# A change to a kernel

A Trainium2 kernel in raw Bass. Each change is traced through the code before it is run; then its result is given, and at the end why.

## The inputs

From the reference program:

~~~python
D_MODEL = 1024
BATCH = 1
SEQ = 512
DEPTH = 2
DEC_BATCH = 1
DEC_SEQ = 64
PAST_LEN = 128
CHUNK = 64
N_PAR_LAYERS = (DEPTH + 1) // 2
N_GM_LAYERS = DEPTH // 2
POOL_WINDOWS = (2, 4, 8, 16)
POOL_GROUPS = 4
POOL_GROUP_DIM = D_MODEL // 8
POOL_WIDTH = POOL_GROUPS * POOL_GROUP_DIM
POOL_STATE = max(POOL_WINDOWS) - 1
N_HEADS = 8
HEAD_DIM = D_MODEL // 16
N_KV_HEADS = 4
Q_PER_KV = N_HEADS // N_KV_HEADS
ATT_WIDTH = N_HEADS * HEAD_DIM
N_IDX_HEADS = 8
IDX_DIM = 64
TOPK_MAX = 256
Q_BLOCK = 128
ROPE_THETA = 500000.0
MIX_WIDTH = POOL_WIDTH + ATT_WIDTH
GM_CHUNK = 128
GM_HALF = D_MODEL
GM_GROUPS = 8
GM_GROUP_DIM = GM_HALF // GM_GROUPS
N_EXPERT_GROUPS = 4
EXPERTS_PER_GROUP = 8
N_EXPERTS = N_EXPERT_GROUPS * EXPERTS_PER_GROUP
TOPK_IN_GROUP = 2
D_EXPERT = D_MODEL // 4
MOE_BLOCK = 128
RMS_EPS = 1e-6
LN_EPS = 1e-5
kernel_name = "hybrid_pool_dsa_gmlp_hmoe_stream_step"
~~~

The reference program's inputs, by name, type and shape:

~~~text
x_prompt: float32 [1, 512, 1024]
x_sample: float32 [1, 64, 1024]
cache_k: float32 [1, 1, 128, 4, 64]
cache_v: float32 [1, 1, 128, 4, 64]
cache_idx_k: float32 [1, 1, 128, 64]
state_pool: float32 [1, 1, 15, 512]
norm_mix: float32 [2, 1024]
norm_ffn: float32 [2, 1024]
norm_final: float32 [1024]
par_w_in: float32 [1, 1024, 2120]
par_pool_w: float32 [1, 4, 128, 128]
par_pool_scale: float32 [1, 512]
par_w_out: float32 [1, 1024, 1024]
gm_w_in: float32 [1, 1024, 2048]
gm_ln_g: float32 [1, 1024]
gm_ln_b: float32 [1, 1024]
gm_ws: float32 [1, 8, 128, 128]
gm_bs: float32 [1, 8, 128]
gm_w_out: float32 [1, 1024, 1024]
moe_router_group: float32 [2, 1024, 4]
moe_router_expert: float32 [2, 1024, 32]
moe_w_gate: float32 [2, 32, 1024, 256]
moe_w_up: float32 [2, 32, 1024, 256]
moe_w_down: float32 [2, 32, 256, 1024]
~~~

## The kernel

This version passes the check below. Parts that the changes do not touch are left out, as marked.

~~~python
from contextlib import ExitStack
import numpy as np
import concourse.bass as bass
from concourse import mybir
F32 = mybir.dt.float32
F32R = mybir.dt.float32r
BF16 = mybir.dt.bfloat16
I32 = mybir.dt.int32
U32 = mybir.dt.uint32
ALU = mybir.AluOpType
ACT = mybir.ActivationFunctionType
AX = mybir.AxisListType
P = 128
D = 1024
C = D // P
# ... lines 16 to 18 left out
ROWS = [P] * (TP // P) + [TS]
T0 = [P * j for j in range(len(ROWS))]
NT = len(ROWS)
# ... lines 22 to 29 left out
NE, EG, NGRP = 32, 8, 4
FE = 256
BLK = 64
PAIRS = NE * BLK // P
MAIN = NE * BLK
NOV = 18
NPB = PAIRS + 1 + NOV // 2 + 1
STEPS = PAIRS + 1
# ... lines 38 to 40 left out
OVB = (NE + 2) * BLK
BIG = 1.0 * 2 ** 14
OOB = 1 << 15
# ... lines 44 to 52 left out
ROUND = 1.5 * 2.0 ** 29
CON = {}
_at = 0
for _name, _w in [("ident", P), ("cos", NT * 8), ("sin", NT * 8), ("tri", P), ("upper", P), ("ones", P),
                  ("iota", P), ("egrp", NE), ("base", NE), ("pick", NE), ("over", NE), ("iotak", NE), ("kept", NE), ("rcnt", NG * 16),
                  ("parts", 4 * NT)]:
# ... lines 59 to 61 left out
def constants():
# ... lines 63 to 78 left out
    put("iota", r)
    put("egrp", e // EG)
    put("base", e * BLK)
    put("pick", np.where(e < 6, -2.0, 0.01 * (e // 2)))
    put("over", (NE + e % 2 - 1) * BLK - e * BLK + BIG)
# ... lines 84 to 86 left out
    parts = np.zeros((P, 2, NT, 2), np.float32)
    for j in range(NT):
        for k in range(2):
            parts[:, 0, j, k], parts[:, 1, j, k] = 2 * T0[j] - OOB, 2 * r + k
    put("parts", parts.reshape(P, -1))
    return con
def build(nc, a, out):
    es = ExitStack()
    with es:
        sb = lambda name, shape, dt=F32: es.enter_context(nc.sbuf_tensor(name, shape, dt))
        sem = lambda name: es.enter_context(nc.semaphore(name))
        ps = [es.enter_context(nc.psum_tensor(f"bank{i}", [P, 512], F32)) for i in range(8)]
# ... lines 99 to 113 left out
        cbf = sb("cbf", [P, 2, P], BF16)
# ... lines 115 to 118 left out
        tab = sb("tab", [P, NPB, 2], I32)
        m8 = sb("m8", [P, 8])
        gates = sb("gates", [P, NT, 2])
        gix = sb("gix", [P, 2], I32)
        six = sb("six", [P, 2], I32)
        order_ = sb("order", [P, NE], I32)
        ovf = sb("ovf", [P, NOV + 2], I32)
        def c_(name, n=None):
            lo, hi = CON[name]
            v = con[:, lo:hi]
            return v.rearrange("p (a b) -> p a b", a=n) if n else v
        ident, cos, sin = c_("ident"), c_("cos", NT), c_("sin", NT)
# ... lines 131 to 142 left out
        assert at[0] <= 8192
# ... lines 144 to 150 left out
        assert at[0] <= 24576
# ... lines 152 to 179 left out
        xT = mid[:, 2048:4096].rearrange("p (b c n) -> p b c n", b=2, c=C)
# ... lines 181 to 185 left out
        hTf = ring[:, 0:C * T].rearrange("p (c t) -> p c t", c=C)
        rounded = lambda name, shape, at: nc.alloc_sbuf_tensor_at(name, shape, F32R, offset=at)
        hTl = rounded("hT_low", [P, C, T], ring_at)
        hTh = rounded("hT_high", [P, C, T], hT_at)
        dwl = rounded("dw_low", [P, 2, C, 512], dw_at)
        high = [rounded(f"dw_high{i}", [P, C, 512], ring_at + 4 * lo) for i, lo in enumerate((4608, 8704))] * 3
        gTh = rounded("gated_high", [P, C, T], ring_at + 4 * 12800)
        gTl = rounded("gated_low", [P, C, T], ring_at + 4 * 17408)
        rq = mid[:, 2048:6144]
        rat = [0]
        def rcut(n, k=None):
# ... lines 197 to 214 stand in the diff
        most = rcut(2).unsqueeze(2)
        ret = rcut(2 * PAIRS).rearrange("p (h i) -> p h i", h=2)
        exc = rcut(NE)
        dlt = rcut(NE)
        slt = rcut(NT * NE, NT)
        slo = [rcut(NT * NE, NT) for _ in range(2)]
        slf = rcut(NT * 2, NT)
# ... lines 222 to 230 stand in the diff
        slhi = rcut(2 * 2 * NT).bitcast(I32).rearrange("p (h a) -> p h a", h=2)
        lim = lem[:, 0, 0:NE]
        mine, moved = lem[:, 1, 0:PAIRS], lem[:, 1, PAIRS:2 * PAIRS]
        now, had, gap = lem[:, 2, 0:1], lem[:, 2, 1:2], lem[:, 2, 2:3]
        shift, step_ = lem[:, 2, 4:6], lem[:, 3, 0:NE]
        colv = lem[:, 4, 0:PAIRS]
        by_half = lambda w: w.rearrange("p (i h) -> p h i", h=2)
        assert rat[0] <= 4096
        s_con, s_small, s_xl = sem("con_loaded"), sem("small_loaded"), [sem(f"x_loaded{j}") for j in range(NT)]
        s_cache, s_gain, s_wr = sem("cache_loaded"), sem("gain_loaded"), sem("router_loaded")
        s_dw, s_dwf = [sem(f"dense_loaded{b}") for b in range(2)], sem("dense_used")
# ... lines 242 to 260 left out
        s_lz, s_lg, s_m, s_cnt, s_slot = sem("logits_zeroed"), sem("logits"), sem("choices"), sem("counts"), sem("slots")
        s_dc, s_bf = sem("vector_chain"), sem("bf16_consts")
        s_ovf, s_nrm4 = sem("overflow_table"), sem("gate_exp_in")
        s_ge, s_gat = sem("gate_exp"), sem("gates")
        s_tab, s_tabc = sem("slots_inverted"), sem("slot_tab_written")
# ... lines 266 to 270 left out
        s_lg3, s_lgc, s_root4, s_xt1 = (sem("logits_of_three_tiles"), sem("three_tiles_logits_copied"), sem("last_root"),
# ... lines 272 to 281 left out
        s_xt, s_xte, s_gud = sem("x_turned"), sem("xT_copied"), sem("gate_up_done")
# ... lines 283 to 288 left out
        o_wgu, o_wd, o_xg, o_t, o_te, o_gu = ([sem(f"ov_{n}{l}") for l in L2] for n in
                                              ("gate_up_loaded", "down_loaded", "gathered", "turned", "xT", "gate_up"))
# ... lines 291 to 302 left out
        UNIT = {t: n for n, t in enumerate(t for t in tasks if t[0] not in ("turn", "index"))}
# ... lines 304 to 308 left out
        logit_bank = (ps[6], ps[4])
# ... lines 310 to 317 left out
        def _(sp):
# ... lines 319 to 344 left out
            def weights(w, l, e, dst, signal):
                sp.dma_start(dst, a[w][l, bass.ds(e, 1)].rearrange("e (p c) n -> p (e c) n", c=C)).then_inc(signal, 16)
# ... lines 347 to 350 left out
            def downs(l, es_, dst, signal):
                for k in range(2):
                    sp.dma_start(dst[:, k], a["moe_w_down"][l, bass.ds(es_[k], 1)]
                                 .rearrange("e (p c) n -> p (e c) n", c=2)).then_inc(signal, 16)
            def store_rows(n, l, tiles=range(NT)):
                for j in tiles:
                    sp.wait_ge(s_h, NT * n + j + 1)
                    sp.dma_start(h_rows[l][T0[j]:T0[j] + ROWS[j], :], row(n, j)[0:ROWS[j], :]).then_inc(s_hst[j % 2], 16)
            def experts(l):
# ... lines 360 to 382 left out
                npairs = sp.value_load(ovf[0:1, NOV + 1:NOV + 2], min_val=0, max_val=NOV // 2)
                with sp.If(npairs > 0):
                    with sp.Fori(0, npairs) as m:
                        sp.wait_ge(o_d[l], m + 1)
                        es_ = [sp.value_load(ovf[0:1, bass.ds(2 * m + k, 1)], min_val=0, max_val=NE - 1) for k in range(2)]
                        for k, e in enumerate(es_):
                            weights("moe_w_gate", l, e, wgu[0][:, k, 0], o_wga[l])
                        for k, e in enumerate(es_):
                            weights("moe_w_up", l, e, wgu[0][:, k, 1], o_wgu[l])
                        for k, e in enumerate(es_):
# ... lines 393 to 431 left out
            downs(0, (4, 5), wdn[2], s_wd[2])
            sp.wait_ge(s_rope, 2 * NT)
            for o, lo, w in ((2, OK_, 256), (3, OV, 256), (4, OKI, 64)):
                dst = out[o][0, 0] if o == 4 else out[o][0, 0].rearrange("t h d -> t (h d)")
                sp.dma_start(dst.rearrange("(j p) n -> p j n", p=P), R[:, 0:4, lo:lo + w]).then_inc(s_kvo, 16)
                dst = out[o + 4][0, 0] if o == 4 else out[o + 4][0, 0].rearrange("t h d -> t (h d)")
                sp.dma_start(dst, R[0:TS, 4, lo:lo + w]).then_inc(s_kvo, 16)
            store_rows(1, 0, range(0, 3))
            sp.wait_ge(s_pv, NU)
            downs(0, (2, 3), wdn[1], s_wd[1])
            store_rows(1, 0, range(3, 4))
# ... lines 443 to 450 stand in the diff
                sp.wait_ge(s_xg[b], 16)
            third_pair(0, 0)
            load_gain(2)
            experts(0)
            combine(0)
            dense(8)
            for b in range(2):
                sp.dma_start(*((lng, a["gm_ln_g"][0].partition_broadcast(P)) if b else
                               (lnb, a["gm_ln_b"][0].partition_broadcast(P)))).then_inc(s_gml, 16)
            sp.dma_start(wsr, a["gm_ws"][0].rearrange("g t s -> t g s")).then_inc(s_gml, 16)
            load_router(1)
# ... lines 462 to 464 left out
            sp.dma_start(gbT, a["gm_bs"][0].partition_broadcast(P)).then_inc(s_gbt, 16)
            dense(10)
            sp.wait_ge(s_ln, NT)
            sp.dma_start(out[10][0, 0], v[0:TS, 4, :]).then_inc(s_gvo, 16)
            dense(11)
            dense(12)
            gate_ups(1, (0, 1), 0, (0,))
            downs(1, (4, 5), wdn[2], s_wd[2])
            third_pair(1, 1)
            gate_ups(1, (0, 1), 0, (1,))
            store_rows(3, 1, range(0, 3))
# ... lines 476 to 483 stand in the diff
            third_pair(1, 0)
            downs(1, (2, 3), wdn[1], s_wd[1])
            load_gain(4)
            experts(1)
            combine(1)
            for j in range(NT):
                sp.wait_ge(s_h, 4 * NT + j + 1)
                dst = out[0][0, T0[j]:T0[j] + P, :] if j < 4 else out[1][0]
                sp.dma_start(dst, row(4, j)[0:ROWS[j], :]).then_inc(s_hst[j % 2], 16)
            sp.wait_ge(s_hst[0], 16 * 9)
            sp.wait_ge(s_hst[1], 16 * 6)
# ... lines 495 to 497 left out
        def _(pool):
            done = [0]
            def link(ins):
                done[0] += 1
                ins.then_inc(s_pc, 1)
                pool.wait_ge(s_pc, done[0])
# ... lines 504 to 513 left out
            for g in range(NG):
# ... lines 515 to 521 left out
                pool.tensor_tensor(dst[:, XP0:XP0 + 16], src[:, XP0:XP0 + 16], c_("rcnt", NG)[:, g, :], ALU.mult)
# ... lines 523 to 526 left out
            def carry(signal, to, before):
                pool.wait_ge(signal, before)
                pool.tensor_tensor(cell[:, to:to + 1], cell[:, 4:5], cell[:, 5:6], ALU.add).then_inc(signal, 1)
            def gather(l, n, b, signal):
                pool.indirect_dma_start(xg[:, b, :], None, h_rows[l], bass.IndirectOffsetOnAxis(ap=tab[:, n, 0:1], axis=0),
                                        bounds_check=T - 1, oob_is_err=False).then_inc(signal, 16)
            def scatter(l, i, b):
                pool.wait_ge(s_yea, i + 1 + STEPS * l)
                pool.wait_ge(s_yed, i + 1 + STEPS * l)
                pool.indirect_dma_start(y_rows[l], bass.IndirectOffsetOnAxis(ap=tab[:, COLUMN[i], 1:2], axis=0), yb[:, b, :], None,
                                        bounds_check=2 * T - 1, oob_is_err=False).then_inc(s_sc[b], 16)
            def weights_low(q):
                for k in range(2):
                    pool.wait_ge(s_hi, 2 * (q - 7) + k + 1)
                    part = dw[:, q % 2, 4 * k:4 * k + 4, :]
                    pool.tensor_tensor(dwl[:, q % 2, 4 * k:4 * k + 4, :], part, high[q - 7][:, 4 * k:4 * k + 4, :].bitcast(F32),
                                       ALU.subtract).then_inc(s_lo, 1)
            def hT_low(j, written, before):
                pool.wait_ge(written, before + j + 1)
# ... lines 546 to 552 stand in the diff
                pool.wait_ge(s_rt4, 2 * (l + 1))
                for b in range(2):
                    gather(l, b, b, s_xg[b])
                pool.wait_ge(s_tabk, l + 1)
                for i in range(STEPS):
                    b = i % 2
                    if i + 2 <= STEPS:
                        pool.wait_ge(s_xt, i + 1 + STEPS * l)
                        if i + 2 < STEPS:
                            gather(l, COLUMN[i + 2], b, s_xg[b])
                        else:
                            gather(l, STEPS, b, o_xg[l])
                    scatter(l, i, b)
                pool.wait_ge(s_ovf, l + 1)
                npairs = pool.value_load(ovf[0:1, NOV + 1:NOV + 2], min_val=0, max_val=NOV // 2)
                with pool.If(npairs > 0):
# ... lines 569 to 571 left out
                    with pool.Fori(0, npairs) as m:
                        pool.wait_ge(o_t[l], m + 1)
                        carry(o_cry[l], 2 * l + 1, 7 * m + 1)
                        pool.tensor_copy(gix[:, :], tab[:, bass.ds(m + STEPS + 1, 1), :].rearrange("p a v -> p (a v)")).then_inc(o_cry[l], 1)
# ... lines 576 to 580 left out
                        pool.tensor_copy(six[:, :], tab[:, bass.ds(m + STEPS, 1), :].rearrange("p a v -> p (a v)")).then_inc(o_cry[l], 1)
# ... lines 582 to 601 left out
        def _(act):
            def copy(dst, src, scale=1.0):
                return act.activation(dst, src, ACT.Copy, scale=scale)
            def split(q):
# ... lines 606 to 610 left out
                for k in range(2):
                    copy(high[q - 7][:, 4 * k:4 * k + 4, :], dw[:, q % 2, 4 * k:4 * k + 4, :]).then_inc(s_hi, 1)
            def turned(j, dsts, low=None, at=None):
                low = 2 * (j % 2) if low is None else low
                at = T0[j] if at is None else at
                for dst in dsts:
                    for k in range(2):
                        ins = copy(dst[:, 4 * k:4 * k + 4, at:at + ROWS[j]],
                                   ps[low + k][:, :].rearrange("p (c t) -> p c t", c=4)[:, :, 0:ROWS[j]])
                return ins
# ... lines 621 to 629 left out
            def hT_copy(n, j, low=None):
                act.wait_ge(s_tp, TURNS[n] + j + 1)
                if n in (1, 3):
                    turned(j, (hTn,), low, 0).then_inc(s_ht, 1)
                elif n == 2:
                    turned(j, (hTh,), low).then_inc(s_hth, 1)
                    turned(j, (hTf,), low).then_inc(s_ht, 1)
                else:
                    turned(j, (hT,), low).then_inc(s_ht, 1)
            def last_copy(l, hf):
                act.wait_ge(s_rt4, 2 * l + hf + 1)
                copy(hT4[:, 4 * hf:4 * hf + 4, :], ps[hf][:, :].rearrange("p (c t) -> p c t", c=4)[:, :, 0:TS]).then_inc(s_rc4, 1)
            def last_rows(l):
                act.wait_ge(s_root4, l + 1)
                copy(row(2 * l + 1, 4)[0:TS, :], row(2 * l + 1, 4)[0:TS, :], st[0:TS, 18:19]).then_inc(s_h, 1)
# ... lines 645 to 666 left out
            def proj_copy(q, j):
# ... lines 668 to 670 left out
                if ROWS[j] == P:
                    copy(R[:, j, order(q):order(q) + QC], acc[:, 0:QC]).then_inc(s_pev, 1)
                else:
                    h = QC // 2
                    copy(R[0:TS, j, order(q):order(q) + h], acc[0:TS, 0:h])
                    copy(R[0:TS, j, order(q) + h:order(q) + QC], acc[TS:P, 0:h]).then_inc(s_pev, 1)
            def heads_turned(j):
# ... lines 678 to 680 left out
                copy(qT[:, :, T0[j]:T0[j] + ROWS[j]], b0[:, :, 0:ROWS[j]], -SCALE)
                dst = kT[:, :, T0[j]:T0[j] + P] if j < 4 else kTs[:, :, PAST:PAST + TS]
                copy(dst, b1[:, :, 0:ROWS[j]]).then_inc(s_te, 1)
            for task in tasks:
                if task[0] == "proj":
                    proj_copy(task[1], task[2])
                elif task[0] == "pool":
# ... lines 688 to 691 left out
                    if m % 2 == 0:
                        copy(line[:, g, XP0:XP0 + HALF], acc[:, 0:HALF]).then_inc(s_pev, 1)
                    else:
                        copy(line[:, g, XP0 + HALF:XP0 + TP], acc[:, 0:TP - HALF])
                        copy(line[:, g, XS0:LINE], acc[:, TP - HALF:HALF]).then_inc(s_pev, 1)
                elif task[0] == "state":
# ... lines 698 to 700 left out
                    copy(pool_out[task[1]][0:HIST, :], unit_bank(n)[0:HIST, :]).then_inc(s_pev, 1)
                elif task[0] == "map":
# ... lines 703 to 706 left out
                    if g < NG:
                        copy(R[:, 0:4, OQI + P * g:OQI + P * (g + 1)], acc[:, :].rearrange("p (j t) -> p j t", j=4),
                             pscale[:, g:g + 1]).then_inc(s_pev, 1)
                    else:
                        for k in range(NG):
                            ins = copy(heads_in[4][k][:, 0:TS], acc[:, TS * k:TS * (k + 1)], pscale[:, k:k + 1])
                        ins.then_inc(s_pev, 1)
                elif task[0] == "turn":
# ... lines 715 to 721 left out
                    if i == 0:
                        copy(kiTs[:, 0:PAST], b0[:, 0, :])
                        copy(line[:, :, XS0 - HIST:XS0], ps[0][:, 128:192].rearrange("p (g n) -> p g n", g=4)[:, :, 0:HIST])
                        copy(kTs[:, :, 0:PAST], b1).then_inc(s_te, 1)
                    else:
                        j = i - 1
                        copy(qiT[:, :, T0[j]:T0[j] + ROWS[j]], b0[:, :, 0:ROWS[j]])
                        dst = kiT[:, T0[j]:T0[j] + P] if j < 4 else kiTs[:, PAST:PAST + TS]
                        copy(dst, b1[:, 0, 0:ROWS[j]]).then_inc(s_te, 1)
# ... lines 731 to 744 left out
            def probsT(u):
# ... lines 746 to 752 left out
                if b < 4:
                    copy(dst[:, 0:b + 1, :], src[:, 0:b + 1, :]).then_inc(s_pte, 1)
                else:
                    copy(dst[:, 0, 0:TS], src[:, 0, 0:TS])
                    copy(dst[0:TS, 1, 0:TS], src[0:TS, 1, 0:TS]).then_inc(s_pte, 1)
            def heads(g):
                b, k = g // NKV, g % NKV
                act.wait_ge(s_pv, 2 * g + 2)
                copy(heads_in[b][4 + k][:, 0:ROWS[b]], ps[4][:, 0:ROWS[b]]).then_inc(s_oe, 1)
# ... lines 762 to 776 left out
                    if g % 4 == 0:
                        square(1, j, 2 * j + 2)
                    elif g % 4 == 2:
                        hT_copy(1, j, 0)
            act.activation(eps[:, 2:3], eps[:, 0:1], ACT.Sqrt)
            square(1, 3, 8)
            hT_copy(1, 3, 2)
            last_copy(0, 0)
            square(1, 4, 10)
            last_copy(0, 1)
            last_rows(0)
            def experts(l):
# ... lines 789 to 801 stand in the diff
                        act.wait_ge(s_hh, i + STEPS * l)
                    act.activation(sg, ps[2 + b][:, 0:FE], ACT.Silu).then_inc(s_sg, 1)
                    if not last:
                        turned(i + 1, 1 - b, first and b == 0)
                    act.wait_ge(s_dd, i + 1 + STEPS * l)
# ... lines 807 to 814 stand in the diff
                    rest(2 * r, 0, r)
                    rest(2 * r + 1, 1, r)
                rest(STEPS - 1, 0, STEPS // 2, last=True)
                act.wait_ge(s_ovf, l + 1)
                npairs = act.value_load(ovf[0:1, NOV + 1:NOV + 2], min_val=0, max_val=NOV // 2)
                with act.If(npairs > 0):
                    with act.Fori(0, npairs) as m:
                        act.wait_ge(o_t[l], m + 1)
                        for k in range(2):
                            ins = copy(xT[:, 1, 4 * k:4 * k + 4, :], ps[k][:, :].rearrange("p (c t) -> p c t", c=4))
                        ins.then_inc(o_te[l], 1)
                        act.wait_ge(o_gu[l], m + 1)
# ... lines 827 to 829 left out
                        copy(yb[:, 1, 512:1024], ps[7][:, :]).then_inc(o_y[l], 1)
# ... lines 831 to 853 left out
            def gated_high(n):
                act.wait_ge(s_gu, n + 1)
                copy(gTh[:, n, :], ut[:, n % 2, :]).then_inc(s_gth, 1)
# ... lines 857 to 871 left out
        def _(dve):
            done = [0]
            def link(ins):
                done[0] += 1
                ins.then_inc(s_dc, 1)
                dve.wait_ge(s_dc, done[0])
# ... lines 878 to 895 left out
            def last_by_gain(n, hf):
                cols = slice(hf * 512, hf * 512 + 512)
# ... lines 898 to 902 left out
            def norm(n, first):
                first(0)
                dve.wait_ge(s_gain, 16 * (n + 1))
                for j in range(NT):
                    if j + 1 < NT:
                        first(j + 1)
                    norm_tile(n, j)
            def rope(j, lo, nh, dup, dst_n):
# ... lines 911 to 913 left out
                co = cos[0:r, j, :].unsqueeze(1).to_broadcast([r, nh, 8])
                si = sin[0:r, j, :].unsqueeze(1).to_broadcast([r, nh, 8])
# ... lines 916 to 926 left out
            dve.tensor_copy(cbf[:, 0, :], c_("upper"))
            dve.tensor_copy(cbf[:, 1, :], c_("ones")).then_inc(s_bf, 1)
            norm(0, lambda j: None)
            dve.wait_ge(s_cache, 64)
            dve.tensor_copy(kdc[:, 0, :].rearrange("p (b n) -> p b n", b=2), kic.unsqueeze(1).to_broadcast([P, 2, HD]))
            for g in range(NKV):
                ins = dve.tensor_copy(kdc[:, 1 + g, :].rearrange("p (b n) -> p b n", b=2),
                                      ckr[:, g * HD:(g + 1) * HD].unsqueeze(1).to_broadcast([P, 2, HD]))
            ins.then_inc(s_dup, 1)
            def index_rope(j):
                dve.wait_ge(s_pev, UNIT["proj", 1, j] + 1)
                rope(j, OQI, NIH + 1, (kdi[0:ROWS[j], j % 2, :].rearrange("p (b n) -> p b n", b=2),
                                       R[0:ROWS[j], j, OKI:OKI + HD].unsqueeze(1).to_broadcast([ROWS[j], 2, HD])), j + 1)
            def heads_rope(j):
# ... lines 941 to 944 left out
                rope(j, OQ, NH + NKV, (kd[0:r, j % 2].rearrange("p a (b n) -> p a b n", b=2),
                                       R[0:r, j, OK_:OK_ + 256].rearrange("p (a n) -> p a n", a=NKV).unsqueeze(2)
                                       .to_broadcast([r, NKV, 2, HD])), j + 6)
# ... lines 948 to 1011 left out
            def choose(lo, hi):
                n, t = hi - lo, slice(lo, hi)
                bc = lambda name: c_(name)[:, 0:NE].unsqueeze(1).to_broadcast([P, n, NE])
                lg4 = ls[:, t, 0:NGRP]
                link(dve.tensor_reduce(mg[:, t, :], lg4, AX.X, ALU.max))
                link(dve.tensor_tensor(lg4, lg4, mg[:, t, :].to_broadcast([P, n, NGRP]), ALU.subtract))
                link(dve.tensor_scalar(igp[:, t, :], lg4, 0.0, float(NGRP), ALU.is_lt, ALU.mult))
                link(dve.tensor_tensor(igp[:, t, :], igp[:, t, :], c_("iota")[:, 0:NGRP].unsqueeze(1).to_broadcast([P, n, NGRP]), ALU.add))
                link(dve.tensor_reduce(igf[:, t, :], igp[:, t, :], AX.X, ALU.min))
                link(dve.tensor_tensor(lem[:, t, :], bc("egrp"), igf[:, t, :].to_broadcast([P, n, NE]), ALU.not_equal))
                link(dve.scalar_tensor_tensor(lem[:, t, :], lem[:, t, :], NEG, ls[:, t, 4:36], ALU.mult, ALU.add))
                for j in range(lo, hi):
                    ins = dve.max(me[:, j, :], lem[:, j, :])
                link(ins)
                for j in range(lo, hi):
                    ins = dve.max_index(ie[:, j, :].bitcast(U32), me[:, j, :], lem[:, j, :])
# ... lines 1028 to 1030 left out
                for k in range(2):
                    ins = dve.tensor_tensor(oh[k][:, t, :], bc("iota"), ief[:, t, k:k + 1].to_broadcast([P, n, NE]), ALU.is_equal)
                link(ins)
            def choose_early(l):
                dve.wait_ge(s_lg3, l + 1)
                dve.memset(nov[:, 0:1], 0.0)
                dve.memset(val[:, :, PAIRS:PAIRS + 1], 1.0)
                dve.tensor_copy(ls[:, 0:3, :], logit_bank[l][:, 0:108].rearrange("p (j n) -> p j n", j=3)).then_inc(s_lgc, 1)
                dve.wait_ge(s_lgc, l + 1)
                choose(0, 3)
                dve.tensor_tensor(mbf[:, 0:3, :], oh[0][:, 0:3, :], oh[1][:, 0:3, :], ALU.add)
# ... lines 1042 to 1079 left out
                    if n == 2 * NT - 1:
                        last_by_gain(3, 1)
                    if hf:
                        norm_tile(2 * k + 1, j)
                    if n == 2 * NT - 2:
                        last_by_gain(3, 0)
                        choose_early(1)
            def route(l):
                bc = lambda name: c_(name)[:, 0:NE].unsqueeze(1).to_broadcast([P, NT, NE])
                dve.wait_ge(s_lg, l + 1)
                dve.tensor_copy(ls[:, 3, :], logit_bank[l][:, 108:144])
                link(dve.tensor_scalar(ls[:, 4, :], logit_bank[l][:, 144:180], st[:, 18:19], None, ALU.mult))
# ... lines 1092 to 1102 stand in the diff
                dve.scalar_tensor_tensor(by_half(lim), ret, -BIG, by_half(c_("over")), ALU.mult, ALU.add)
# ... lines 1104 to 1110 stand in the diff
                for k in range(2):
                    ins = dve.tensor_tensor(slo[k], slt, oh[k], ALU.mult)
                link(ins)
                for k in range(2):
                    ins = dve.tensor_reduce(slf[:, :, k:k + 1], slo[k], AX.X, ALU.add)
                link(ins)
                slot_i = slf.rearrange("p j k -> p (j k)")
                link(dve.tensor_copy(slhi[:, 0], slot_i))
                dve.tensor_scalar(slhi[:, 1], slhi[:, 0], P - 1, None, ALU.bitwise_and)
                link(dve.tensor_scalar(slhi[:, 0], slhi[:, 0], 7, None, ALU.logical_shift_right))
                link(dve.tensor_copy(slh, slhi))
                dve.tensor_tensor(ohl, c_("iota").unsqueeze(1).to_broadcast([P, 2 * NT, P]),
                                  slh[:, 1].unsqueeze(2).to_broadcast([P, 2 * NT, P]), ALU.is_equal)
                link(dve.tensor_tensor(ohh, c_("iota")[:, 0:NPB].unsqueeze(1).to_broadcast([P, 2 * NT, NPB]),
                                       slh[:, 0].unsqueeze(2).to_broadcast([P, 2 * NT, NPB]), ALU.is_equal))
                parts = c_("parts", 2)
# ... lines 1127 to 1135 stand in the diff
                link(dve.tensor_tensor(by_half(step_), by_half(step_), shift.unsqueeze(2).to_broadcast([P, 2, PAIRS]), ALU.mult))
                dve.tensor_tensor(order_[:, :], step_, c_("iota")[:, 0:NE], ALU.add).then_inc(s_ord, 1)
                colp = ps[5][:, 192:192 + PAIRS]
                for h in range(2):
                    ins = dve.tensor_copy(mine[64 * h:64 * h + 64, :], ret[64 * h:64 * h + 64, h, :])
                link(ins)
                link(dve.tensor_tensor(moved, mine, colp, ALU.mult))
                dve.tensor_reduce(had, mine, AX.X, ALU.add)
                link(dve.tensor_reduce(now, moved, AX.X, ALU.add))
# ... lines 1145 to 1151 stand in the diff
                link(dve.tensor_scalar(inc, inc, -float(OVB - BLK), 1.0 / BLK, ALU.add, ALU.mult))
                link(dve.tensor_tensor(ov1, c_("iota")[:, 0:NOV].unsqueeze(2).to_broadcast([P, NOV, NE]), inc.unsqueeze(1).to_broadcast([P, NOV, NE]), ALU.is_ge))
                link(dve.tensor_reduce(ov2[:, 0:NOV].unsqueeze(2), ov1, AX.X, ALU.add))
                link(dve.tensor_scalar(ov2[:, 0:NOV], ov2[:, 0:NOV], float(NE - 1), None, ALU.min))
                link(dve.tensor_copy(ov2[:, NOV:NOV + 1], inc[:, NE - 1:NE]))
                link(dve.tensor_scalar(ov2[:, NOV + 1:NOV + 2], inc[:, NE - 1:NE], 1.0, None, ALU.add))
                link(dve.tensor_copy(ovf[:, :], ov2))
                dve.tensor_scalar(ovf[:, NOV + 1:NOV + 2], ovf[:, NOV + 1:NOV + 2], 1, None, ALU.logical_shift_right).then_inc(s_ovf, 1)
                dve.wait_ge(s_ge, l + 1)
                link(dve.tensor_reduce(gdf[:, :, 0:1], gex, AX.X, ALU.add))
                link(dve.tensor_scalar(gdf[:, :, 1:2], gsm[:, :, 1:2], 1.0, None, ALU.add))
# ... lines 1163 to 1171 stand in the diff
                    if not (first and b == 0):
                        dve.wait_ge(s_ht2, i + STEPS * l)
                    dve.tensor_tensor(hh, sg, ps[2 + b][:, FE:2 * FE], ALU.mult).then_inc(s_hh, 1)
                    dve.wait_ge(s_ht2, i + 1 + STEPS * l)
                    if not first:
                        dve.wait_ge(s_dd, i - 1 + STEPS * l)
                    dve.tensor_copy(hhT[:, b], ps[4][:, 0:256].rearrange("p (c n) -> p c n", c=2)).then_inc(s_hte, 1)
                    dve.wait_ge(s_dd, i + 1 + STEPS * l)
                    if not first:
                        dve.wait_ge(s_sc[b], 16 * g + 16 * FILLED[b] * l)
                    dve.tensor_copy(yb[:, b, 0:512], ps[6][:, :]).then_inc(s_yed, 1)
# ... lines 1183 to 1189 left out
                npairs = dve.value_load(ovf[0:1, NOV + 1:NOV + 2], min_val=0, max_val=NOV // 2)
# ... lines 1191 to 1222 left out
            for k in range(2):
                ins = dve.tensor_tensor(wsm[:, 4 * k:4 * k + 4, :], ps[k][:, :].rearrange("p (g n) -> p g n", g=4),
                                        c_("tri").unsqueeze(1).to_broadcast([P, 4, P]), ALU.mult)
# ... lines 1226 to 1247 left out
            def gate(n):
# ... lines 1249 to 1253 left out
                dve.tensor_tensor(um[:, 0:TP].rearrange("p (j t) -> p j t", j=4), ps[lo][:, :].rearrange("p (j t) -> p j t", j=4),
                                  gbT[:, n, :].unsqueeze(1).to_broadcast([P, 4, P]), ALU.add)
# ... lines 1256 to 1268 left out
        def _(pe):
# ... lines 1270 to 1285 left out
            def split_product(acc, q, j, hi, lo, ready=None, between=None):
                cols = slice(T0[j], T0[j] + ROWS[j])
                for c in range(C):
# ... lines 1289 to 1292 left out
                    for n, (left, right) in enumerate(((hi, high[q - 7]), (hi, dwl[:, q % 2]), (lo, high[q - 7]))):
# ... lines 1294 to 1296 left out
            def late_low_product(acc, q, j, hi, lo, between):
                cols = slice(T0[j], T0[j] + ROWS[j])
                pe.wait_ge(s_hth, j + 1)
                for c in range(C):
                    if c == C // 2:
                        between()
                    for n, right in enumerate((high[q - 7], dwl[:, q % 2])):
# ... lines 1304 to 1308 left out
            def plain_steps(bank, q, j, w, left, signal, n):
                r = ROWS[j]
                for c in range(C):
# ... lines 1312 to 1315 left out
                    if c == C - 1:
                        ins.then_inc(signal, 1)
                        if j == NT - 1:
                            pe.wait_ge(signal, n + 1)
# ... lines 1320 to 1414 left out
            def logits(l, i):
# ... lines 1416 to 1420 left out
                for c in range(C):
                    ins = pe.matmul(logit_bank[l][0:r, 36 * i:36 * i + 36], hTn[:, c, 0:r], wr[:, c, :],
# ... lines 1423 to 1432 left out
            def last_logits(l, hf):
                pe.wait_ge(s_rc4, 2 * l + hf + 1)
                for c in range(4 * hf, 4 * hf + 4):
                    ins = pe.matmul(logit_bank[l][0:TS, 144:180], hT4[:, c, :], wr[:, c, :], start=(c == 0), stop=(c == C - 1))
# ... lines 1437 to 1460 left out
            def probs_turn(g):
# ... lines 1462 to 1468 left out
                for u in (2 * g, 2 * g + 1):
                    pe.wait_ge(s_pr, u + 1)
                    for c, (k, _) in enumerate(chunks(b)):
                        ins = turn(ps[u % 2][0:k, c * P:c * P + r], sm[0:r, u % 4, c * P:c * P + k], r)
                    ins.then_inc(s_ptp, 1)
            def values(g):
# ... lines 1475 to 1482 left out
                for c, (k, vals) in enumerate(ch):
# ... lines 1484 to 1553 left out
                        pe.wait_ge(s_ops, 10 * k + n + 1)
                        pe.nop().then_inc(s_dwf, 1)
                    if NT + 1 < n < 2 * NT - 1:
                        logits(k, j - 2)
                    if NT < n < 2 * NT - 1:
                        norm_turn(2 * k + 1, j - 1)
                last_tiles(k)
            def route(l):
                pe.wait_ge(s_m, l + 1)
                pe.wait_ge(s_bf, 1)
                for j in range(NT):
# ... lines 1565 to 1576 stand in the diff
                        ins = pe.matmul(ps[5][:, 192:192 + NPB], ohl[0:r, i, :], sval[0:r, h, i],
                                        start=(i == 0 and h == 0), stop=(i == 2 * NT - 1 and h == 1))
                ins.then_inc(s_tab, 1)
            def experts(l):
                def turn_rows(b):
                    for c in range(C):
                        ins = turn(ps[c // 4][:, (c % 4) * P:(c % 4 + 1) * P], xg[:, b, c:D:C], P)
                    return ins
                def up(b, w, first=False, up_landed=None, over=False):
                    for i in range(2):
                        if up_landed and i:
                            pe.wait_ge(*up_landed)
                        for c in range(C):
                            if first and i == 0 and c == C // 2:
                                pe.wait_ge(s_xt1, l + 1)
                            for k in range(2):
                                ins = pe.matmul(ps[2 + b][64 * k:64 * k + 64, FE * i:FE * i + FE],
                                                xT[:, b, c, 64 * k:64 * k + 64], w[:, k, i, c, :], start=(c == 0), stop=(c == C - 1))
# ... lines 1595 to 1608 left out
                def turned(i, b, g, first=False):
                    pe.wait_ge(s_xg[b], 16 * g + 16 * FILLED[b] * l)
                    if not first:
                        pe.wait_ge(s_xte, i + STEPS * l)
                    turn_rows(b).then_inc(s_xt, 1)
                def pair(i, b, g, w, gw, first=False, last=False):
                    landed = 32 * gw + 32 * FILLS[w] * l
                    pe.wait_ge(s_wga[w], landed)
                    pe.wait_ge(s_xte, i + 1 + STEPS * l)
                    if not first:
                        pe.wait_ge(s_hh, i - 1 + STEPS * l)
                    up(b, wgu[w], first and b == 0, (s_wgu[w], landed)).then_inc(s_gud, 1)
                    if not last:
                        turned(i + 1, 1 - b, g + b)
                    pe.wait_ge(s_hh, i + 1 + STEPS * l)
                    if not (first and b == 0):
                        pe.wait_ge(s_hte, i + STEPS * l)
                    turn_hidden().then_inc(s_ht2, 1)
                    pe.wait_ge(s_wd[w], 32 * gw + 32 * FILLS[w] * l)
                    pe.wait_ge(s_hte, i + 1 + STEPS * l)
                    if not (first and b == 0):
                        pe.wait_ge(s_yea, i + STEPS * l)
# ... lines 1631 to 1636 stand in the diff
                pair(3, 1, 2, 0, 2)
                pair(4, 0, 3, 1, 2)
                pair(5, 1, 3, 2, 2)
                with pe.Fori(3, AFTER // 2) as r:
                    pair(2 * r, 0, r + 1, 0, r)
                    pair(2 * r + 1, 1, r + 1, 1, r)
                pair(AFTER, 0, AFTER // 2 + 1, 1, AFTER // 2 - 1)
                for i in range(AFTER + 1, STEPS):
                    if i == STEPS - 1:
                        pe.wait_ge(s_dd, STEPS - 1 + STEPS * l)
                        pe.nop().then_inc(o_d[l], 1)
                    pair(i, i % 2, i // 2 + 1, (i - 1) % 2, (i - 1) // 2, last=i == STEPS - 1)
                pe.wait_ge(s_ovf, l + 1)
                npairs = pe.value_load(ovf[0:1, NOV + 1:NOV + 2], min_val=0, max_val=NOV // 2)
# ... lines 1651 to 1689 left out
            def u_in(n):
                q, cols = 9 + n // 4, slice(n % 4 * P, (n % 4 + 1) * P)
# ... lines 1692 to 1694 left out
                for c in range(C):
                    for i, (w, rows) in enumerate(((high[q - 7], hTh), (dwl[:, q % 2], hTh), (high[q - 7], hTl))):
                        for k in range(2):
                            ins = pe.matmul(ps[u_bank(n) + k][:, 0:HALF], w[:, c, cols], rows[:, c, k * HALF:(k + 1) * HALF],
# ... lines 1699 to 1730 left out
def kernel(**inputs):
# ... lines 1732 to 1740 left out
    outs = [nc.dram_tensor(f"out_{i}", shape, F32, kind="ExternalOutput").ap() for i, shape in enumerate(_OUTS)]
# ... lines 1742 to 1744 left out
~~~

## The check

Each version is built for the chip and then run in the instruction-level simulator with its race detector on. The run must end, and the outputs must be finite and agree with the reference within bounds. A version can fail by a data race, a semaphore race, a deadlock, NaN or inf, wrong values, a read of memory that it has not written, or a refusal by the build. The simulator fills memory that was never written with NaN and refuses most reads of bytes that still belong to an earlier tile.

## Change 1, to the kernel above

~~~diff
--- before.py
+++ after.py
@@ -197,18 +197,23 @@
             w = rq[:, rat[0]:rat[0] + n]
             rat[0] += n
             return w.rearrange("p (j n) -> p j n", j=k) if k else w
-        ls = rcut(NT * 36, NT)
+        qoh = rcut(NT * 4 * BLK // 2).bitcast(BF16).rearrange("p (j e r) -> p j e r", j=NT, e=4)
+        qval = rcut(16).bitcast(BF16)[:, 0:NT * 6].rearrange("p (j q v) -> p j q v", j=NT, q=2)
+        qm = rcut(NT * 4, NT)
+        qrank = rcut(NT * 4, NT)
+        qhigh = rcut(2)
         igp = rcut(NT * NGRP, NT)
         mg = rcut(NT, NT)
         igf = rcut(NT, NT)
-        lem = rcut(NT * NE, NT)
         me = rcut(NT * 8, NT)
         ie = rcut(NT * 8, NT)
+        assert rat[0] <= C * P
+        rat[0] = C * P
+        ls = rcut(NT * 36, NT)
+        lem = rcut(NT * NE, NT)
         ief = rcut(NT * 2, NT)
         oh = [rcut(NT * NE, NT) for _ in range(2)]
         mbf = rcut(NT * NE // 2).bitcast(BF16).rearrange("p (j n) -> p j n", j=NT)
-        cnt = rcut(NE)
-        cnti = rcut(NE).bitcast(I32)
         nov = rcut(NE + 1)
         inc = rcut(NE)
         val = rcut(2 * (PAIRS + 1)).rearrange("p (h i) -> p h i", h=2)
@@ -222,9 +227,10 @@
         gex = rcut(NT * 4, NT)
         gsm = rcut(NT * 2, NT)
         gdf = rcut(NT * 2, NT)
-        ov1 = rcut(NOV * NE, NOV)
         ov2 = rcut(NOV + 2)
-        ohl = rcut(NT * P).bitcast(BF16).rearrange("p (a n) -> p a n", a=2 * NT)
+        first_or_ov = rcut(NT * P)
+        ohl = first_or_ov.bitcast(BF16).rearrange("p (a n) -> p a n", a=2 * NT)
+        ov1 = first_or_ov[:, 0:NOV * NE].rearrange("p (j n) -> p j n", j=NOV)
         ohh = rcut(2 * NT * NPB, 2 * NT)
         sval = rcut(2 * NT * NPB).bitcast(BF16).rearrange("p (h a q) -> p h a q", h=2, a=2 * NT)
         slh = rcut(2 * 2 * NT).rearrange("p (h a) -> p h a", h=2)
@@ -443,8 +449,8 @@
             sp.wait_ge(s_ops, 2 * NT)
             sp.wait_ge(s_kvo, 16 * 6)
             downs(0, (0, 1), wdn[0], s_wd[0])
+            store_rows(1, 0, range(4, NT))
             gate_ups(0, (2, 3), 1, (0,))
-            store_rows(1, 0, range(4, NT))
             gate_ups(0, (2, 3), 1, (1,))
             third_pair(0, 1)
             for b in range(2):
@@ -476,8 +482,8 @@
             sp.wait_ge(s_dwf, 13)
             downs(1, (0, 1), wdn[0], s_wd[0])
             store_rows(3, 1, range(3, 4))
+            store_rows(3, 1, range(4, NT))
             gate_ups(1, (2, 3), 1, (0,))
-            store_rows(3, 1, range(4, NT))
             gate_ups(1, (2, 3), 1, (1,))
             for b in range(2):
                 sp.wait_ge(s_xg[b], 16 * FILLED[b] + 16)
@@ -546,7 +552,7 @@
                 cols = slice(T0[j], T0[j] + ROWS[j])
                 pool.tensor_tensor(hTl[:, :, cols], hTf[:, :, cols], hTh[:, :, cols].bitcast(F32), ALU.subtract).then_inc(s_hl, 1)
             for l in range(2):
-                pool.wait_ge(s_tabc, l + 1)
+                pool.wait_ge(s_tabc, 2 * l + 1)
                 for b in range(2):
                     pool.wait_ge(s_hst[b], 16 * ((3 - b) * (l + 1)))
                 pool.wait_ge(s_tp, (2 * NT - 1) * (l + 1))
@@ -789,13 +795,19 @@
                 act.wait_ge(s_nrm4, l + 1)
                 act.activation(gex[:, :, :], ls[:, :, 0:4], ACT.Exp)
                 act.activation(gsm[:, :, 1:2], gdf[:, :, 0:1], ACT.Exp).then_inc(s_ge, 1)
-                def turned(i, b, first=False, halves=2):
+                def turned(i, b, first=False):
                     act.wait_ge(s_xt, i + 1 + STEPS * l)
-                    if not first:
+                    if first:
+                        act.wait_ge(s_gat, l + 1)
+                    else:
                         act.wait_ge(s_gud, i - 1 + STEPS * l)
-                    for k in range(halves):
+                    for k in range(2):
                         ins = copy(xT[:, b, 4 * k:4 * k + 4, :], ps[k][:, :].rearrange("p (c t) -> p c t", c=4))
                     ins.then_inc(s_xte, 1)
+                def first_turned():
+                    act.wait_ge(s_xt, 1 + STEPS * l)
+                    for k, signal in enumerate((s_xte, s_xt1)):
+                        copy(xT[:, 0, 4 * k:4 * k + 4, :], ps[k][:, :].rearrange("p (c t) -> p c t", c=4)).then_inc(signal, 1)
                 def rest(i, b, g, first=False, last=False):
                     act.wait_ge(s_gud, i + 1 + STEPS * l)
                     if not (first and b == 0):
@@ -807,8 +819,7 @@
                     if not first:
                         act.wait_ge(s_sc[b], 16 * g + 16 * FILLED[b] * l)
                     copy(yb[:, b, 512:1024], ps[7][:, :]).then_inc(s_yea, 1)
-                act.wait_ge(s_gat, l + 1)
-                turned(0, 0, True, 1)
+                first_turned()
                 rest(0, 0, 0, True)
                 rest(1, 1, 0, True)
                 with act.Fori(1, STEPS // 2) as r:
@@ -1092,11 +1103,29 @@
                 choose(3, NT)
                 dve.nop().then_inc(s_nrm4, 1)
                 dve.tensor_tensor(mbf[:, 3:NT, :], oh[0][:, 3:NT, :], oh[1][:, 3:NT, :], ALU.add).then_inc(s_m, 1)
-                dve.wait_ge(s_cnt, l + 1)
+                parts = c_("parts", 2).rearrange("p h (j k) -> p h j k", j=NT)
+                dve.tensor_tensor(qm, oh[0][:, :, 0:4], oh[1][:, :, 0:4], ALU.add)
+                dve.tensor_copy(qval[:, :, :, 0], parts[:, 0])
+                link(dve.tensor_tensor(qval[:, :, :, 1:3], oh[1][:, :, 0:4].rearrange("p j (q i) -> p j q i", q=2),
+                                       parts[:, 1, :, 0:1].unsqueeze(2).to_broadcast([P, NT, 2, 2]), ALU.add))
+                dve.wait_ge(s_cnt, 2 * l + 1)
+                pp = ps[5][:, 0:160].rearrange("p (j n) -> p j n", j=NT)
+                link(dve.scalar_tensor_tensor(qrank, pp[:, :, 0:4], 1.0, qm, ALU.add, ALU.mult))
+                dve.tensor_tensor(qoh, c_("iota")[:, 1:BLK + 1].unsqueeze(1).unsqueeze(1).to_broadcast([P, NT, 4, BLK]),
+                                  qrank.unsqueeze(3).to_broadcast([P, NT, 4, BLK]), ALU.is_equal).then_inc(s_slot, 1)
+                dve.wait_ge(s_cnt, 2 * l + 2)
                 link(dve.tensor_scalar(nov[:, 1:NE + 1], ps[5][:, 160:192], -0.5 * (BLK + 1), ROUND, ALU.add, ALU.add))
                 link(dve.tensor_scalar(nov[:, 1:NE + 1], nov[:, 1:NE + 1], -ROUND, 0.0, ALU.add, ALU.max))
                 novh = by_half(nov[:, 1:NE + 1])
                 link(dve.scalar_tensor_tensor(val[:, :, 0:PAIRS], novh, float(BLK), by_half(c_("pick")), ALU.is_equal, ALU.add))
+                dve.wait_ge(s_tab, 2 * l + 1)
+                found = ps[7][:, 0:6].rearrange("p (q v) -> p q v", q=2)
+                link(dve.tensor_scalar(qhigh, found[:, :, 0], float(OOB), None, ALU.add))
+                for h in range(2):
+                    rows = slice(64 * h, 64 * h + 64)
+                    ins = dve.tensor_tensor(tab[rows, 0:2, 1], qhigh[rows, :], found[rows, :, 1 + h], ALU.add)
+                link(ins)
+                dve.tensor_scalar(tab[:, 0:2, 0], tab[:, 0:2, 1], 1, None, ALU.logical_shift_right).then_inc(s_tabc, 1)
                 link(dve.tensor_reduce(most, val, AX.X, ALU.max))
                 link(dve.tensor_tensor(ret, val[:, :, 0:PAIRS], most.to_broadcast([P, 2, PAIRS]), ALU.is_ge))
                 link(dve.scalar_tensor_tensor(novh, ret, -float(BLK), novh, ALU.mult, ALU.add))
@@ -1104,7 +1133,6 @@
                 link(dve.tensor_tensor_scan(exc, c_("ones")[:, 0:NE], nov[:, 0:NE], float(OVB - BLK), ALU.mult, ALU.add))
                 link(dve.tensor_tensor(dlt, exc, c_("base"), ALU.subtract))
                 link(dve.tensor_tensor(dlt, dlt, lim, ALU.min))
-                pp = ps[5][:, 0:160].rearrange("p (j n) -> p j n", j=NT)
                 link(dve.scalar_tensor_tensor(slt, pp, float(BLK), dlt.unsqueeze(1).to_broadcast([P, NT, NE]), ALU.is_ge, ALU.mult))
                 link(dve.tensor_tensor(slt, slt, pp, ALU.add))
                 link(dve.tensor_tensor(slt, slt, bc("base"), ALU.add))
@@ -1127,9 +1155,9 @@
                 for h in range(2):
                     ins = dve.tensor_tensor(sval[:, h], ohh, parts[:, h].unsqueeze(2).to_broadcast([P, 2 * NT, NPB]), ALU.mult)
                 ins.then_inc(s_slot, 1)
-                dve.wait_ge(s_tab, l + 1)
-                link(dve.tensor_scalar(tab[:, :, 1], ps[5][:, 192:192 + NPB], float(OOB), None, ALU.add))
-                dve.tensor_scalar(tab[:, :, 0], tab[:, :, 1], 1, None, ALU.logical_shift_right).then_inc(s_tabc, 1)
+                dve.wait_ge(s_tab, 2 * l + 2)
+                link(dve.tensor_scalar(tab[:, 2:NPB, 1], ps[5][:, 194:192 + NPB], float(OOB), None, ALU.add))
+                dve.tensor_scalar(tab[:, 2:NPB, 0], tab[:, 2:NPB, 1], 1, None, ALU.logical_shift_right).then_inc(s_tabc, 1)
                 link(dve.tensor_tensor(by_half(step_), ret, by_half(c_("iotak")), ALU.mult))
                 link(dve.tensor_reduce(shift.unsqueeze(2), by_half(step_), AX.X, ALU.add))
                 link(dve.tensor_tensor(by_half(step_), by_half(c_("kept")), ret, ALU.subtract))
@@ -1145,7 +1173,7 @@
                 dve.scalar_tensor_tensor(gap, colp[:, KEPT // 2:KEPT // 2 + 1], had, now, ALU.mult, ALU.subtract)
                 link(dve.scalar_tensor_tensor(moved, c_("iota")[:, 0:PAIRS], float(KEPT // 2), mine, ALU.is_equal, ALU.subtract))
                 link(dve.scalar_tensor_tensor(colv, moved, gap, colp, ALU.mult, ALU.subtract))
-                dve.wait_ge(s_tabc, l + 1)
+                dve.wait_ge(s_tabc, 2 * l + 2)
                 link(dve.tensor_scalar(tab[:, 3:PAIRS, 1], colv[:, 3:PAIRS], -1.0, float(OOB), ALU.mult, ALU.add))
                 dve.tensor_scalar(tab[:, 3:PAIRS, 0], tab[:, 3:PAIRS, 1], 1, None, ALU.logical_shift_right).then_inc(s_tabk, 1)
                 link(dve.tensor_tensor(inc, exc, nov[:, 1:NE + 1], ALU.add))
@@ -1163,9 +1191,6 @@
                 link(dve.tensor_tensor(gdf[:, :, 0:1], gdf[:, :, 0:1], gdf[:, :, 1:2], ALU.mult))
                 link(dve.reciprocal(gates[:, :, 0:1], gdf[:, :, 0:1]))
                 dve.tensor_tensor(gates[:, :, 1:2], gates[:, :, 0:1], gsm[:, :, 1:2], ALU.mult).then_inc(s_gat, 1)
-                dve.wait_ge(s_gat, l + 1)
-                dve.wait_ge(s_xt, 1 + STEPS * l)
-                dve.tensor_copy(xT[:, 0, 4:8, :], ps[1][:, :].rearrange("p (c t) -> p c t", c=4)).then_inc(s_xt1, 1)
             def experts(l):
                 def pair(i, b, g, first=False):
                     dve.wait_ge(s_sg, i + 1 + STEPS * l)
@@ -1565,12 +1590,21 @@
                     for i in range(j + 1):
                         k, r = ROWS[i], ROWS[j]
                         w = cbf[0:k, 0, 0:r] if i == j else cbf[0:k, 1, 0:r]
-                        pe.matmul(ps[5][0:r, NE * j:NE * j + NE], w, mbf[0:k, i, :], start=(i == 0), stop=(i == j))
+                        ins = pe.matmul(ps[5][0:r, NE * j:NE * j + NE], w, mbf[0:k, i, :], start=(i == 0), stop=(i == j))
+                ins.then_inc(s_cnt, 1)
                 for i in range(NT):
                     ins = pe.matmul(ps[5][:, 160:192], cbf[0:ROWS[i], 1, :], mbf[0:ROWS[i], i, :],
                                     start=(i == 0), stop=(i == NT - 1))
                 ins.then_inc(s_cnt, 1)
-                pe.wait_ge(s_slot, l + 1)
+                pe.wait_ge(s_slot, 2 * l + 1)
+                for q in range(2):
+                    for j in range(NT):
+                        r = ROWS[j]
+                        ins = pe.matmul(ps[7][:, 3 * q:3 * q + 3], qoh[0:r, j, 2 * q:2 * q + 2, :].rearrange("p e r -> p (e r)"),
+                                        qval[0:r, j, q, :], start=(j == 0), stop=(j == NT - 1))
+                ins.then_inc(s_tab, 1)
+            def whole_table(l):
+                pe.wait_ge(s_slot, 2 * l + 2)
                 for i in range(2 * NT):
                     for h in range(2):
                         r = ROWS[i // 2]
@@ -1631,6 +1665,7 @@
                         pe.wait_ge(s_yed, i + STEPS * l)
                     down(b, wdn[w]).then_inc(s_dd, 1)
                 turned(0, 0, 1, True)
+                whole_table(l)
                 pair(0, 0, 1, 0, 1, first=True)
                 pair(1, 1, 1, 1, 1, first=True)
                 pair(2, 0, 2, 2, 1)
~~~

### Trace

1. The diff, in order.
   - Scratch: `qoh`, `qval`, `qm`, `qrank`, `qhigh` are added. `igp`, `mg`, `igf`, `me`, `ie` join them below column 1024 of `rq`, and the rest starts at 1024. `cnt` and `cnti` go, and `ov1` shares bytes with `ohl`.
   - SP: the store of tile 4 moves ahead of `gate_ups(.., (2, 3), 1, (0,))` in both layers.
   - Pool: `s_tabc` is waited at `2 * l + 1`.
   - ACT: `first_turned` copies both halves of `xT[:, 0]`, and `s_gat` now guards only the first `turned`.
   - DVE route: an early table for columns 0 and 1 uses `ps[5]`, `ps[7]`, `s_cnt`, `s_slot`, `s_tab`, `s_tabc`. Later waits double, and the copy of `ps[1]` goes.
   - PE route: an extra `s_cnt` increment, early matmuls into `ps[7]`, and `whole_table` after `turned(0, 0, 1, True)`.

2. Space. With NT=5 the low part is 640+16+20+20+2+20+5+5+40+40 = 808, within 1024. From 1024: `ls` 1204, `lem` 1364, `ief` 1374, `oh` 1694, `mbf` 1774, `nov` 1807, `inc` 1839, `val` 1873, `most` 1875, `ret` 1907, `exc` 1939, `dlt` 1971, `slt` 2131, `slo` 2451, `slf` 2461. Then the gate cuts reach 2501, `ov2` 2521, the shared cut 3161, `ohh` 3431, `sval` 3701, `slh` 3721, `slhi` 3741. That fits 4096. `ov1` needs 576 of the 640 words.

3. Overlay with `xT`. `xT` is `mid[:, 2048:4096]`, so `xT[:, 0]` is `rq` 0 to 1023 and `xT[:, 1]` is 1024 to 2047. Is the low half still read when `first_turned` writes it? That copy waits `s_xt` for the first turn. The turn needs `s_xg[0]`, so it needs the gather, which needs `s_tabc` 2l+1, given by DVE after its last printed use of `qhigh`. PE read `qoh` and `qval` before its `s_tab` increment, earlier on its queue, and DVE waited on that. The printed uses of `igp`, `mg`, `igf`, `me` and `ie` are in `choose`, before all this (lines 1028 to 1030 are left out). `xT[:, 1]` is written by `turned(1, 1, True)`, closed by `act.wait_ge(s_gat, l + 1)`.

4. `ov1` over `ohl`: DVE writes `ov1` after `dve.wait_ge(s_tab, 2 * l + 2)`, whose increment sits on the last matmul that reads `ohl`. Ordered.

5. Does `sg` now get written too early? ACT's first Silu no longer follows `s_gat`. Where `sg` lies is left out, so no fault can be rested on it.

6. Stores. Tile 4's store waits `s_h` for the row that `last_rows` gives, which ACT issues before `experts`. Pool wants 48 and 32 on the two `s_hst` in layer 0, and 96 and 64 in layer 1. Tiles 0, 2, 4 and 1, 3 give those. The end counts 16\*9 and 16\*6 hold.

7. Values. `pp` is the zero-based rank, since `slt` moves a row where `pp >= BLK`. `qrank = (pp+1)*qm` against iota 1 to 64 gives the block position, with 0 and ranks past 64 unmatched. `qval` holds 256j-32768, which is 256 times an integer of at most 128, and 2r plus `oh[1]`, at most 255. Both are exact in bf16. An empty slot gives 0+OOB, out of bounds as wanted. Column `1 + h` belongs to expert 2q+h, as rows 64h to 64h+63 do. Experts under 6 have `pick` -2, so they are not returned. Values agree.

8. Legality. `qrank` and the `tab` additions each take one PSUM tensor and one SBUF tensor. Matmul operands are bf16, and each output is 3 columns of one bank. The group q=1 clears the bank's written bits after group q=0 has finished, which leaves q=0's data alone.

9. Deadlock? PE emits `turned(0, ...)` ahead of `whole_table`, so it waits for a gather. That gather needs only `s_tabc` 2l+1, which needs `s_tab` 2l+1, which needs `s_slot` 2l+1, all earlier than `whole_table`. DVE then reaches `s_slot` 2l+2 without needing PE. No cycle appears on the printed lines.

10. Second half of the first turn. `turned(1, ...)` rewrites `ps[0]` and `ps[1]` on `s_xte` 1, which now stands for half 0 only. `up` with `first` has already waited `s_xt1` on the same queue. Closed.

11. Bank 5 at the split count. PE ends the `pp` matmuls into `ps[5][0:r, NE * j:NE * j + NE]` with `ins.then_inc(s_cnt, 1)` and goes straight into five matmuls to `ps[5][:, 160:192]`, with no wait between. DVE passes `dve.wait_ge(s_cnt, 2 * l + 1)` and reads `pp = ps[5][:, 0:160]` for `qrank`. Does anything hold those five matmuls until that read ends? PE's next wait is `pe.wait_ge(s_slot, 2 * l + 1)`, after them. DVE's next, `s_cnt` 2l+2, comes after the read. So the two are unordered.

12. Are disjoint columns enough? Columns 0 to 159 and 160 to 191 lie in one 2 KiB bank, and both accesses cover all four quadrants (`pp` is read on all partitions, and the ones operand has 128 columns). The Trainium skill's page "PSUM — Partial Sum Buffer" states that a TensorE write and a VectorE read on the same bank and quadrant collide whether or not the bytes are the same, that the hardware does not arbitrate, and that PSUM is to be guarded by bank. Before the change the only `s_cnt` increment stood after both groups, so DVE read a quiet bank. The kernel also keeps `s_lgc`, "three_tiles_logits_copied", for a logit bank used in two parts.

13. Bank 7 and `whole_table`. DVE reads `found` after `s_tab` 2l+1, while PE is next writing `ps[0]`, `ps[1]`. `whole_table` writes `ps[5]` only after `s_slot` 2l+2, past the DVE reads of `pp` and the counts. `down` reaches `ps[7]` only after DVE has copied `hhT`. These are ordered.

14. Weighing. The only unordered pair found is in bank 5, in each layer's routing: the read for `qrank` against the matmuls to columns 160 to 191. It is met first in layer 0, before any output depends on the table. No ordering excludes it, though a detector that compares bytes alone would let it through, and then the values should be right. The forecast is a data race of the PSUM bank kind.

Verdict before the run: it fails with a data race (chance of passing: 24 in 100).

### Result

The version failed with a data race.

~~~text
PsumBankConflict: PSUM bank conflict (core 0): DVE READ(bank5) and the earlier PE WRITE(bank5) both use PSUM bank 5, partitions 0-31, and nothing orders them: the earlier instruction is PE instruction #845 and engine DVE is only synchronized with PE instructions through #841.
Prior Instruction I-5774 :  PE Matmult out=[dt.float32@bank5_set+160:[[512, 128], [1, 32]]] in=[dt.bfloat16@mid_set+7580:[[14336, 128], [1, 32]], dt.bfloat16@cbf_set+128:[[256, 128], [1, 128]]] start_tensor_calc=False stop_tensor_calc=False tile_size=(128, 128) tile_position=(0, 0) 
Current Instruction I-3749 : DVE TensorScalarPtr wait:S[counts]>=1 out=[dt.float32@mid_set+2724:[[7168, 128], [1, 20]]] in=[dt.float32@bank5_set:[[512, 128], [32, 5], [1, 4]], 1, dt.float32@mid_set+2704:[[7168, 128], [1, 20]]] op0=AluOpType.add reverse0=False op1=AluOpType.mult reverse1=False apply_transpose=False is_tensor_scalar_addr=False is_scalar_tensor_tensor=True is_tensor_tensor_scan=False negate_second_output=False  update:S[vector_chain]++1
~~~

## Trying a fix

Step 11 found it: DVE I-3749 reads bank5 for `qrank` at `counts` 1, synchronized through PE #841, while PE #845 (I-5774) writes bank5+160, unordered. The read needs `s_cnt` 2l+2, which follows both groups; reordering the groups would still leave one writing that bank.

~~~diff
--- before.py
+++ after.py
@@ -1109,5 +1109,5 @@
                 link(dve.tensor_tensor(qval[:, :, :, 1:3], oh[1][:, :, 0:4].rearrange("p j (q i) -> p j q i", q=2),
                                        parts[:, 1, :, 0:1].unsqueeze(2).to_broadcast([P, NT, 2, 2]), ALU.add))
-                dve.wait_ge(s_cnt, 2 * l + 1)
+                dve.wait_ge(s_cnt, 2 * l + 2)
                 pp = ps[5][:, 0:160].rearrange("p (j n) -> p j n", j=NT)
                 link(dve.scalar_tensor_tensor(qrank, pp[:, :, 0:4], 1.0, qm, ALU.add, ALU.mult))
~~~

The second `s_cnt` increment sits on the last of the five total matmuls, so every PE write to bank 5 ends before `pp` is read; PE writes it again only in `whole_table`, after `s_slot` 2l+2. PE needs nothing from DVE to reach that count, so no cycle appears. The early table stays. What remains is a second fault hidden so far, in left-out uses of bank 7, `sg` or the overlaid scratch. A pass is more likely than not. Chance of passing: 68 in 100.

The patched version passed the check.

The run confirms the cause and the single wait as its cure, though the patched version was not run on a chip. The overlap of the `qrank` read with the five totals matmuls is given up; the early table stays. "PE needs nothing from DVE" is false: `route` first waits `s_m`, which DVE has already given. "Reordering the groups would still leave one writing" fails too: totals first, with the increment after the `pp` group, would also serve.

## Why change 1 failed

The rule that decides the case is that a PSUM bank is guarded by bank and 32-partition quadrant, so disjoint columns do not help. It comes from the message and from the Trainium skill's PSUM page.

In the kernel before the change the only `s_cnt` increment followed both groups, so `dve.wait_ge(s_cnt, l + 1)` covered them.

A chip would be harmed if the two overlap, which issue order invites: the page gives `PSUM_COLLISION`, status 1004 and wrong data for colliding readers.

The trace in hindsight. Steps 11 and 12 decided it and hold: step 11 found the unordered pair, step 12 the bank and quadrant rule. Three wordings need care. The "now" in step 10 marks no change: before the change `turned(0, 0, True, 1)` already gave `s_xte` after half 0 alone. In step 9 DVE does not reach `s_slot` 2l+2 "without needing PE": it waits `s_cnt` 2l+2 and `s_tab` 2l+1. PE gives both before `whole_table`, so there is still no cycle there. Nor does the first gather need "only" `s_tabc` 2l+1, as step 9 says: Pool also waits both `s_hst`, `s_tp` and `s_rt4` before it. Some of the lines that give these are left out, so that they close no cycle rests on the patched version having run to its end.

The counts hold on recounting: 808 words in the low part, 3741 in all, 48 and 32 then 96 and 64 on `s_hst`, 9 and 6 at the end, and 128 and 255 for the bf16 values.

The result settles step 14's doubt whether the detector compares bytes alone: it compares banks. The message names a pair in layer 0 only; for layer 1 the claim rests on the same printed lines.

Step 5 was left open by the left-out place of `sg`, and step 3 rested in part on lines 1028 to 1030; the patched version, which keeps both as the change left them, passed.

To carry over. When a change moves or adds a semaphore increment in the middle of a run of matmuls, list what TensorE writes after it with no wait that orders it behind the read, and check that no such write shares a PSUM bank and quadrant with the read just released, even at other columns.
